# A change to a kernel

A Trainium2 kernel in raw Bass. Each change is traced through the code before it is run; then its result is given, and at the end why.

## The inputs

From the reference program:

~~~python
D_MODEL = 1024
BATCH = 1
SEQ = 512
DEPTH = 1
DEC_BATCH = 1
DEC_SEQ = 32
PAST_LEN = 256
CHUNK = 64
D_CONV = D_MODEL // 2
CONV_A_W = 3
D_SSD = D_MODEL // 2
SSD_HEAD_DIM = 64
SSD_HEADS = D_SSD // SSD_HEAD_DIM
SSD_GROUPS = 2
SSD_HPG = SSD_HEADS // SSD_GROUPS
SSD_STATE = 128
SSD_CONV_W = 4
XBC_DIM = D_SSD + 2 * SSD_GROUPS * SSD_STATE
IN_SIZES = (D_CONV, D_CONV, D_CONV, D_SSD, XBC_DIM, SSD_HEADS)
IN_DIM = sum(IN_SIZES)
D_MIX = D_CONV + D_SSD
N_MEM = 256
MEM_HEADS = 4
MEM_HEAD_DIM = D_MODEL // MEM_HEADS
D_ATT = MEM_HEADS * MEM_HEAD_DIM
PEER_HEADS = 8
N_KEYS = 128
N_EXPERTS = N_KEYS * N_KEYS
PEER_TOPK = 16
PEER_DK = 256
PEER_DK_HALF = PEER_DK // 2
PEER_BLOCK = 128
EPS = 1e-6
kernel_name = "hybrid_stream_conv_ssd_peer_step"
~~~

The reference program's inputs, by name, type and shape:

~~~text
x_prompt: float32 [1, 512, 1024]
x_sample: float32 [1, 32, 1024]
mem_prompt: float32 [1, 256, 1024]
cache_conv_a: float32 [1, 1, 2, 512]
cache_conv_ssd: float32 [1, 1, 3, 1024]
state_ssd: float32 [1, 1, 8, 64, 128]
cache_mem_k: float32 [1, 1, 256, 4, 256]
cache_mem_v: float32 [1, 1, 256, 4, 256]
ln_mix_w: float32 [1, 1024]
w_in: float32 [1, 1024, 3080]
conv_a_w: float32 [1, 3, 512]
conv_s_w: float32 [1, 4, 1024]
conv_s_b: float32 [1, 1024]
dt_bias: float32 [1, 8]
a_log: float32 [1, 8]
d_skip: float32 [1, 8]
ssd_norm_w: float32 [1, 512]
w_out: float32 [1, 1024, 1024]
ln_mem_w: float32 [1, 1024]
mem_norm_w: float32 [1, 1024]
w_mq: float32 [1, 1024, 1024]
w_mk: float32 [1, 1024, 1024]
w_mv: float32 [1, 1024, 1024]
w_mo: float32 [1, 1024, 1024]
ln_ffn_w: float32 [1, 1024]
w_pq: float32 [1, 1024, 2048]
sub_keys: float32 [1, 8, 2, 128, 128]
u_tab: float32 [1, 16384, 1024]
v_tab: float32 [1, 16384, 1024]
final_norm_w: float32 [1024]
~~~

## The kernel

This version passes the check below. Parts that the changes do not touch are left out, as marked.

~~~python
from contextlib import ExitStack
import numpy as np
import concourse.bass as bass
from concourse import mybir
ALU = mybir.AluOpType
ACT = mybir.ActivationFunctionType
AXX = mybir.AxisListType.X
F32 = mybir.dt.float32
U32 = mybir.dt.uint32
P = 128
D = 1024
DC = D // P
SEQ, SAM = 512, 32
NT = 5
NP = SEQ // P
DCONV, DSSD, XBC = 512, 512, 1024
HS, HP, NS = 8, 64, 128
NMEM, MH, MD = 256, 4, 256
PH, NK, TOPK = 8, 128, 16
# ... lines 20 to 22 left out
BW = 256
NW = 3
# ... lines 25 to 27 left out
OH_TOK = 4
# ... lines 29 to 32 left out
SR = 3
HRING = 24
# ... lines 35 to 50 stand in the diff
        for part in ("s1", "s2", "s3", "s4"):
            s += [(part, t)]
            if part in ("s2", "s3"):
                s += [(part + "b", t)]
            s += between[n]
            n += 1
        if t >= NP - 1:
            s += [("ho", t - NP + 1)]
    return s
def dense(g):
    s = []
    if g == 0:
        s += [("const",)]
# ... lines 64 to 70 stand in the diff
            s += [("memn", "gc v".split().index(b))]
    s += [("keep", g, "u"), ("keep", g, "x0")]
    s += [("ca", g, 0), ("ca", g, 1), ("in", g, "x1", 0), ("ca", g, 2), ("in", g, "x1", 1), ("ca", g, 3), ("cs", g, 0),
# ... lines 74 to 120 stand in the diff
    return DVE_US.get(x[0], 0.0)
def rt(t, h):
    return [("rt", t, h, k) for k in range(4)]
def soft(t):
    return [("sme", t), ("smd", t)]
def merged(a, b):
    s, na, nb = [], 0, 0
    while na < len(a) or nb < len(b):
        if nb == len(b) or na < len(a) and nb * len(a) >= na * len(b):
            s.append(a[na])
            na += 1
        else:
            s.append(b[nb])
            nb += 1
    return s
def batches(t):
    s = []
    for k in range(0, P // OH_TOK, 2):
        s += [("oh", t, k), ("oh", t, k + 1), ("gb", t, k), ("gb", t, k + 1)]
    return s
# ... lines 141 to 147 stand in the diff
            slots += [("d", i, k)] + [("v", i - 1, 0)] * (i > 0 and k == 1) + [("v", i - 1, k)] * (i > 0 and k > 0)
            slots += [("leave", 0)] * (i == PH + 1 and k == 1) + [("leave", 3)] * (i == 2 * PH + 1 and k == 1)
# ... lines 150 to 205 stand in the diff
    pace = lambda x: dve_us(x) if x[0] in ("d", "v", "add", "final") else 0.0
    total, used, nlk = sum(pace(x) for x in extra), 0.0, HRING
# ... lines 208 to 226 left out
def jobs_of(seg):
# ... lines 228 to 239 left out
    if k == "kt":
        return [(seg, "A" if seg[1:3] != (0, 0) else "D")]
    if k == "sc":
# ... lines 243 to 249 stand in the diff
    if k == "s2":
        return [(("ab", seg[1], 0), "A"), (("ab", seg[1], 1), "A")]
# ... lines 252 to 260 left out
JOBS = [j for seg in PLAN for j in jobs_of(seg)]
SEQN = {k: n for n, (k, _) in enumerate(JOBS)}
# ... lines 263 to 269 left out
ROUTED = {s[1:3]: n for n, s in enumerate(x for x in PLAN if x[0] == "rt" and x[3] == 3)}
SOFTS = [s[1] for s in PLAN if s[0] == "sme"]
# ... lines 272 to 278 stand in the diff
    BLOCKS += [("w_in", 1536 + BW * q, ("z", _g, q, _l)) for q in range(2)]
    if _g == 0:
        BLOCKS += [(w, BW * q, ("kv", kv, q, 1)) for kv, w in enumerate(("w_mk", "w_mv")) for q in range(4)]
# ... lines 282 to 285 left out
BLOCK_AT = {b: i for i, b in enumerate((w, c, k[1] if k[0] != "kv" else 0) for w, c, k in BLOCKS)}
# ... lines 287 to 297 left out
def build_program(nc, a, o):
    ctx = ExitStack()
    with ctx:
        def sb(name, shape, dt=F32):
            return ctx.enter_context(nc.sbuf_tensor(name, shape, dt))
        def sem(name):
            return ctx.enter_context(nc.semaphore(name))
        X = sb("X", [P, NT, D])
        XN = sb("XN", [P, NT, D])
        ident = sb("ident", [P, P])
# ... lines 308 to 311 left out
        VB = sb("VB", [P, 3 * HS])
# ... lines 313 to 319 left out
        EARLY = sb("EARLY", [P, 1024])
        M = sb("M", [P, 33224])
        PT_ = sb("PEER", [P, 5960])
        PSB = ctx.enter_context(nc.psum_tensor("PSB", [P, 8, 512], F32))
# ... lines 324 to 333 left out
        DTV = cut(EARLY, 512, 8, 3 * HS)
        SMT, WDT, OC = EARLY[:, 704:704 + SM_ROWS], cut(EARLY, 816, DC, HS), EARLY[:, 880:944]
        E3, EX, HX, HU = EARLY[:, 944:968], EARLY[:, 968:992], cut(EARLY, 992, 8, 3), cut(EARLY, 1016, 4, 2)
        RING, SCO, ARO = 6144, 14336, 18432
        def ar(off, *shape):
            return cut(M, ARO + off, *shape)
        WB = cut(M, 0, NW, DC, BW)
# ... lines 341 to 343 left out
        SCA = cut(M, SCO, 2, 2 * PH * NK)
        STG = cut(M, SCO, 2, P, CH_TOK)
        ACC = XN[:, 0, :]
# ... lines 347 to 361 stand in the diff
        CBM = ar(9160, 2, P)
        Y = ar(9416, HS, HP)
        T1 = ar(9928, HS, HP)
# ... lines 365 to 376 left out
        KB = [ar(4096, 2, D), ar(6144, 2, D)]
        VV = ar(4096, 2, 2, D)
        KTB = ar(8192, 2, DC, NMEM)
# ... lines 380 to 386 stand in the diff
            n = int(np.prod(shape))
            v = PT_[:, g_[0]:g_[0] + n]
# ... lines 389 to 404 left out
        SCS = take_(2, 256)
# ... lines 406 to 409 left out
        TT = take_(2, 3, P)
        OHF = take_(2 * OH_TOK * 2 * P)
        OH = [cut(OHF, k * OH_TOK * 2 * P, OH_TOK, 2, P) for k in range(2)]
# ... lines 413 to 416 left out
        kb_in, vv_in, sk_in, gain_in = map(sem, "kb_in vv_in sk_in gain_in".split())
        w_in = [sem(f"w_in{i}") for i in range(NW)]
        const_step, const_ok = sem("const_step"), sem("const_ok")
        pe_done = sem("pe_done")
# ... lines 421 to 423 left out
        xs_done = sem("xs_done")
        conv_done, silu_done, kept = sem("conv_done"), sem("silu_done"), sem("kept")
        oc_done, outs = sem("oc_done"), sem("outs")
        sp_nx, sp_e, sp_u, sp_l, ea_done, dta_done = map(sem, "sp_nx sp_e sp_u sp_l ea_done dta_done".split())
        da_done, dec_done, ex_done, le_done, m_done, xdt_done, xdd_done, hst_done, y_done = map(
            sem, "da_done dec_done ex_done le_done m_done xdt_done xdd_done hst_done y_done".split())
        ya_done, mx_done, p_done = map(sem, "ya_done mx_done p_done".split())
        topk_step, topk_done, lg_done, exps_done, gates_step, gates_done = map(
            sem, "topk_step topk_done lg_done exps_done gates_step gates_done".split())
        relaid_x, relaid_s = sem("relaid_x"), sem("relaid_s")
        ua_in, va_in = [sem(f"ua_in{r}") for r in range(RR)], [sem(f"va_in{r}") for r in range(RR)]
        u_used, v_added, gelu_done, w_done = map(sem, "u_used v_added gelu_done w_done".split())
# ... lines 436 to 453 stand in the diff
            eng.wait_ge(ev[OWNER[key]], ORD[key] + 1)
        def bank_of(key):
            return PSB[:, SEQN[key] % NB, :]
        def bc(ap, shape):
            return ap.broadcast_to(shape)
# ... lines 459 to 462 left out
        def wait_routed(eng, t):
            eng.wait_ge(topk_done, routed_up_to(t))
        def score_at(t, b):
            if t < 2:
                return SCA[:, t, 512 * b:512 * (b + 1)]
# ... lines 468 to 474 stand in the diff
            sp.dma_start(WB[:, i % NW], a[name][0, :, col:col + BW].rearrange("(c p) n -> p c n", p=P)).then_inc(w_in[i % NW], 16)
# ... lines 476 to 478 left out
        def _(sp):
# ... lines 480 to 482 left out
            for name, r, pat in (("ln_mix_w", SM_MIX, "l (c p) -> (l c) p"), ("mem_norm_w", SM_MEMN, "l (c p) -> (l c) p"),
# ... lines 484 to 487 left out
                src = a[name].rearrange(pat, p=P)
# ... lines 489 to 495 left out
            for i, name in enumerate(("dt_bias", "a_log", "d_skip")):
                sp.dma_start(VB[:, i * HS:(i + 1) * HS], a[name].broadcast_to([P, HS])).then_inc(vec_in, 16)
            for i in range(NW, len(BLOCKS)):
                name, col, key = BLOCKS[i]
                if i == BLOCK_AT[("w_in", 1536, 0)]:
                    for t in range(2, NP):
                        sp.dma_start(X[:, t, :], xp[t]).then_inc(x_in[t], 16)
                    sp.dma_start(X[0:SAM, NP, :], a["x_sample"].rearrange("b p d -> (b p) d")).then_inc(x_in[NP], 16)
                    sp.dma_start(GAIN[:, :], a["ln_ffn_w"].broadcast_to([P, D])).then_inc(gain_in, 16)
                if i == BLOCK_AT[("w_mq", 2 * BW, 0)]:
                    wait_drained(sp, ("kv", 0, 3, 1))
                    sp.dma_start(o["mk"].rearrange("l b (t p) h d -> p (l b t) (h d)", p=P), K0).then_inc(outs, 16)
# ... lines 508 to 513 stand in the diff
                    for j, dst in enumerate(("st_p", "st_s")):
# ... lines 515 to 534 stand in the diff
            yp = o["y_prompt"].rearrange("b (t p) d -> (b t) p d", p=P)
            ublocks = a["u_blocks"]
            vblocks = a["v_tab"].rearrange("l (b p) d -> (l b) p d", p=P)
            def u_block(b):
                if b >= SR:
                    sp.wait_ge(lk_done, b - SR + 1)
                sp.dma_start(UBLK[:, b % SR], ublocks[b]).then_inc(ublk_in[b % SR], 16)
            def v_block(b):
                if b >= SR:
                    sp.wait_ge(vd_done, b - SR + 1)
                sp.dma_start(VBLK[:, b % SR], vblocks[b]).then_inc(vblk_in[b % SR], 16)
# ... lines 546 to 550 left out
            def leave(t):
                sp.wait_ge(y_norm, FINALS.index(t) + 1)
                dst = yp[t] if t < NP else o["y_sample"].rearrange("b p d -> (b p) d")
                sp.dma_start(dst, X[0:rows(t), t, :]).then_inc(y_out, 16)
            sp.wait_ge(xs_done, SCALED.index(("norm", 2, NP)) + 1)
            for q in range(1, 4):
                sp.dma_start(XN[q * SAM:(q + 1) * SAM, NP, :], XN[0:SAM, NP, :]).then_inc(relaid_x, 16)
            wait_job(sp, BLOCKS[-3][2])
            u_block(0)
            u_block(1)
            wait_job(sp, BLOCKS[-2][2])
            u_block(2)
            v_block(0)
            wait_job(sp, BLOCKS[-1][2])
            v_block(1)
            v_block(2)
            wait_drained(sp, ("sc", NP, 3))
            for q in range(4):
                sp.dma_start(SCS[q * SAM:(q + 1) * SAM, :, :].rearrange("p h k -> p (h k)"),
                             score_at(NP, q)).then_inc(relaid_s, 16)
            for seg in PLAN:
                if seg[0] == "lk" and seg[1] + SR < NBLK:
# ... lines 573 to 642 left out
        def _(pe):
# ... lines 644 to 654 left out
            def transposes(key, parts, n=P):
                b = open_job(key)
                for c, src in enumerate(parts):
                    k = src.shape[0]
                    last = pe.transpose(b[0:n, c * P:c * P + k], src, ident[0:k, 0:k])
                done(last)
# ... lines 661 to 670 left out
            def turn(ph, t):
# ... lines 672 to 700 left out
            def oc():
# ... lines 702 to 705 left out
            def kt(g, st, q):
                if q == 0:
# ... lines 708 to 714 stand in the diff
                if t == TG[group(t)][0]:
# ... lines 716 to 718 left out
                cs, lt = loc(t, 3), TG[g].index(t)
# ... lines 720 to 741 left out
            def s3(t):
                n, st, cs = rows(t), int(t == NP), loc(t, 3)
# ... lines 744 to 779 left out
            def q_(g, m):
                if m == 0:
                    wait_drained(pe, ("xt", 1, TG[g][-1], 1))
                feature_major(("q", g, m), use_block("w_mq", BW * (m // 2), g), m % 2, XTg[g], NG[g])
            def a1(t):
# ... lines 785 to 791 stand in the diff
                    for h in range(2):
# ... lines 793 to 797 left out
            def a2(t):
                g, n, st = group(t), rows(t), int(t == NP)
# ... lines 800 to 803 left out
                wait_drained(pe, ("pt", t, 1))
# ... lines 805 to 811 stand in the diff
                        h = (4 * q + c) // 2
# ... lines 813 to 816 left out
            def mo(g, q, t):
                if q == 0:
                    wait_drained(pe, ("ot", t, 1))
# ... lines 820 to 823 left out
            def pq(g, m):
# ... lines 825 to 827 left out
            def sc(t, b4):
# ... lines 829 to 837 left out
            nbank = [0]
            def small_bank():
                n = nbank[0]
                nbank[0] += 1
                if n >= 2:
                    pe.wait_ge(g_out, n - 1)
                return PSB[:, 6 + n % 2, :]
            settled = []
            def settle():
                if not settled:
                    for key, _ in JOBS[-NB:]:
                        wait_drained(pe, key)
                    settled.append(True)
            def tt(t):
# ... lines 852 to 865 stand in the diff
                    bank = open_job(("gb", t, n))
# ... lines 867 to 874 stand in the diff
                if ("gb", t, n) not in SMALL:
# ... lines 876 to 878 left out
            def lk(b):
                settle()
                if b == 0:
                    pe.wait_ge(xd_done, 2)
                if b >= 2:
                    pe.wait_ge(h_done, b - 1)
                pe.wait_ge(ublk_in[b % SR], 16 * (b // SR + 1))
# ... lines 886 to 909 left out
        def _(act):
            def begin(key):
                wait_job(act, key)
                return bank_of(key)
            def drained(ins):
                ins.then_inc(ev["A"], 1)
# ... lines 916 to 924 left out
            def norm(ph, t):
# ... lines 926 to 931 left out
            def turn(ph, t):
# ... lines 933 to 941 left out
            def in_(g, b, m):
                if OWNER[("in", g, b, m)] == "D":
                    return
                dst, base, hist = {"gc": (U, 0, 2), "gb": (GB, 0, 0), "x0": (XB, 0, 3), "x1": (XB, 4, 3)}[b]
# ... lines 946 to 958 left out
            def cs(g, c):
# ... lines 960 to 976 left out
            def s2(t):
                n = rows(t)
                wait_drained(act, ("ac", t))
                for k in range(2):
# ... lines 981 to 985 left out
                    drained(last)
# ... lines 987 to 994 left out
            def ho(k):
                if k == 0:
# ... lines 997 to 1007 stand in the diff
                g = group(t)
                for u in TG[g]:
                    wait_drained(act, ("xt", 2, u, 1))
                act.copy(XN[:, t, :].rearrange("p (c n) -> p c n", c=DC), XTg[g][:, :, loc(t)]).then_inc(xd_done, 1)
            def a1(t):
                n, o4 = rows(t), (pos(t) % 2) * MH
                if t != TG[group(t)][0]:
                    wait_job(act, ("pt", ORDER[pos(t) - 1], 1))
# ... lines 1016 to 1035 left out
            def pq(g, m):
                drained(act.copy(QPg[g][:, m, :], begin(("pq", g, m))[:, 0:NG[g]]))
            def sc(t, b4):
                if (t, b4) == (3, 0):
                    act.wait_ge(xs_done, SCALED.index(("norm", 2, NP)) + 1)
                if (t, b4) == (3, 2):
                    act.wait_ge(outs, 16 * 8)
                b = begin(("sc", t, b4))
                drained(act.copy(score_at(t, b4), b[0:rows(t), :]))
# ... lines 1045 to 1048 left out
            def gelu(i):
                par = i % 2
                act.wait_ge(u_used, (i + 1) * TOPK)
# ... lines 1052 to 1058 stand in the diff
                    act.wait_ge(wr_done, b - HRING + 1)
                act.activation(HR[:, b % HRING, :], PSB[:, 4 + b % 2, 0:2 * P], ACT.Gelu).then_inc(h_done, 1)
            def oh(t, n):
                d = DENSE.index(t)
                m, c = d * P // OH_TOK + n, n * OH_TOK
                act.wait_ge(hot_done, m + 1)
                for j in range(OH_TOK):
                    first = OH[m % 2][:, j, 0, :]
                    last = act.activation(first, first, ACT.Copy, scale=TT[:, d, 2, c + j:c + j + 1])
                last.then_inc(oh_done, 1)
            def gb(t, n):
# ... lines 1070 to 1110 left out
        def _(dve):
            def begin(key):
                wait_job(dve, key)
                return bank_of(key)
            def drained(ins):
                ins.then_inc(ev["D"], 1)
# ... lines 1117 to 1129 left out
            def const():
# ... lines 1131 to 1134 left out
                drained(dve.tensor_copy(HST[:, 1, :], b))
                dve.memset(HST[:, 0, :], 0.0).then_inc(hst_done, 1)
            def norm(ph, t):
# ... lines 1138 to 1142 left out
                                             op0=ALU.mult, op1=ALU.mult).then_inc(xs_done, 1)
                    return
# ... lines 1145 to 1152 stand in the diff
                rs = inv_rms(("memn", t), P)
                dve.tensor_scalar(MEM[:, t, :], MEM[:, t, :], rs, None, ALU.mult).then_inc(xs_done, 1)
                for q in range(2):
                    scaled_drain(("mt", t, q), MT[:, 4 * q:4 * q + 4, t * P:(t + 1) * P], SM_MEMN + 4 * q, P)
# ... lines 1157 to 1171 stand in the diff
                if b == "v":
# ... lines 1173 to 1176 left out
                    drained(last)
# ... lines 1178 to 1181 left out
                drained(last)
# ... lines 1183 to 1185 left out
            def keep(g, b):
# ... lines 1187 to 1197 stand in the diff
                    last.then_inc(oc_done, 1)
                else:
                    link(last)
            def ca(g, c):
                if c == 0:
                    wait_block(g, "gb")
# ... lines 1204 to 1209 left out
                dve.tensor_tensor(GB[:, c, 0:ln], GB[:, c, 0:ln], acc, ALU.mult).then_inc(ya_done, 1)
                dve.wait_ge(ya_done, 4 * g + c + 1)
            def cs(g, c):
                ln = LX[g] - 3
                w = lambda k: SMT[:, SM_CS + 8 * k + c:SM_CS + 8 * k + c + 1]
# ... lines 1215 to 1224 stand in the diff
                    link(dve.scalar_tensor_tensor(out=acc, in0=XB[:, c, k:k + ln], scalar=w(k), in1=acc, op0=ALU.mult, op1=ALU.add))
                dve.scalar_tensor_tensor(out=acc, in0=XB[:, c, 3:3 + ln], scalar=w(3), in1=acc, op0=ALU.mult, op1=ALU.add).then_inc(conv_done, 1)
            def dt(g):
                w, nt = HS * len(TG[g]), len(TG[g])
                r = lambda k: DTV[:, k, 0:w]
# ... lines 1230 to 1240 stand in the diff
                dve.tensor_scalar(r(3), r(2), 1.0, None, ALU.add).then_inc(sp_u, 1)
                dve.wait_ge(sp_u, g + 1)
# ... lines 1243 to 1257 left out
            def oc():
                drained(dve.tensor_copy(OCT[:, :], begin(("oc",))[0:64, 0:P]))
            def kt(g, st, q):
# ... lines 1261 to 1289 left out
            def s3(t):
                n, g, st = rows(t), group(t), int(t == NP)
# ... lines 1292 to 1296 left out
            def s3b(t):
                n, g, st = rows(t), group(t), int(t == NP)
# ... lines 1299 to 1315 left out
            def residual(kind):
                def add(g, q, t):
                    n = rows(t)
                    b = begin((kind, g, q, t))
                    xs = X[0:n, t, q * BW:(q + 1) * BW]
                    drained(dve.tensor_tensor(xs, b[0:n, 0:BW], xs, ALU.add))
# ... lines 1322 to 1333 left out
            def routing(t, hd):
                base = ROUTED[(t, hd)] * TOPK_LINKS
                src = (SCS[:, hd, :] if t == NP else score_at(t, hd // 2)[:, 256 * (hd % 2):256 * (hd % 2) + 256]).rearrange("p (a b) -> p a b", a=2)
# ... lines 1337 to 1423 left out
            def add(i, s):
                t, par, n = step_tile(i), i % 2, i * TOPK + s
                ring_in(dve, va_in, i, s)
                if s == 0:
                    dve.wait_ge(w_done, i + 1)
                row, w = VA[:, s % RR, :], WT[:, par, s:s + 1]
                if n == 2 * PH * TOPK:
                    dve.tensor_scalar(ACC, row, w, None, ALU.mult).then_inc(v_added, 1)
                    return
                acc = ACC if t == NP else X[:, t, :]
                if n:
                    dve.wait_ge(v_added, n)
                dve.scalar_tensor_tensor(out=acc, in0=row, scalar=w, in1=acc, op0=ALU.mult, op1=ALU.add).then_inc(v_added, 1)
# ... lines 1437 to 1440 left out
            def last_adds(i):
                weigh(i)
# ... lines 1443 to 1458 stand in the diff
                    x = X[0:SAM, NP, hf * 512:(hf + 1) * 512]
                    last = dve.tensor_tensor(x, PSB[0:SAM, 6 + hf, :], x, ALU.add)
                last.then_inc(closed, 1)
# ... lines 1462 to 1471 stand in the diff
                        dve.wait_ge(oh_used, SMALL.index(before) + 1)
                    else:
                        wait_job(dve, before)
                hot = OH[m % 2]
                whole = [P, OH_TOK, 2, P]
                keys = TT[:, d, 0:2, c:c + OH_TOK].rearrange("p a k -> p k a")
                dve.tensor_tensor(hot, bc(iota[:, :].unsqueeze(1).unsqueeze(1), whole), bc(keys.unsqueeze(3), whole),
                                  ALU.is_equal).then_inc(hot_done, 1)
# ... lines 1480 to 1514 left out
def kernel(**inputs):
# ... lines 1516 to 1520 left out
    arrays, ins, outs = {}, {}, {}
    given = dict(inputs)
    given["u_blocks"] = _np.asarray(inputs["u_tab"]).reshape(NBLK, P, DC, P).transpose(0, 3, 2, 1)
    for name in _INS:
        arr = _np.ascontiguousarray(given[name])
        arrays[f"in_{name}"] = arr
        ins[name] = nc.dram_tensor(f"in_{name}", arr.shape, _mybir.dt.from_np(arr.dtype), kind="ExternalInput").ap()
    for name, shape in _OUTS:
        outs[name] = nc.dram_tensor(f"out_{name}", shape, _mybir.dt.float32, kind="ExternalOutput").ap()
# ... lines 1530 to 1532 left out
~~~

## The check

Each version is built for the chip and then run in the instruction-level simulator with its race detector on. The run must end, and the outputs must be finite and agree with the reference within bounds. A version can fail by a data race, a semaphore race, a deadlock, NaN or inf, wrong values, a read of memory that it has not written, or a refusal by the build. The simulator fills memory that was never written with NaN and refuses most reads of bytes that still belong to an earlier tile.

## Change 1, to the kernel above

~~~diff
--- before.py
+++ after.py
@@ -35,16 +35,19 @@
 WRING = 4
 SM_MIX, SM_MEMN, SM_LMEM, SM_SSD, SM_CA, SM_CS, SM_CB, SM_HA, SM_HS = 0, 8, 16, 24, 28, 40, 72, 80, 88
 SM_ROWS = 112
-TG = [[0, 1], [2, 3, 4]]
-ORDER = TG[0] + TG[1]
-NG = [2 * P, 2 * P + SAM]
+TG = [[0], [1, 2], [3, 4]]
+LAST = len(TG) - 1
+ORDER = TG[0] + TG[1] + TG[2]
+WG = [P, 2 * P, P]
+NG = [P, 2 * P, P + SAM]
 DENSE = [1, 2]
 def rows(t):
     return P if t < NP else SAM
 def group(t):
-    return int(t in TG[1])
+    return [t in tiles for tiles in TG].index(True)
 def pos(t):
     return ORDER.index(t)
+KV_A, KV_B, KV_C = 3, 7, 11
 def soft_chain(tiles, between):
     s, n = [], 0
     for t in tiles:
@@ -64,7 +67,7 @@
         for t in TG[0]:
             s += [("norm", 0, t), ("turn", 0, t)]
     else:
-        s += [("turn", 0, t) for t in TG[1]]
+        s += [("turn", 0, t) for t in TG[g]]
     for b in ("gc", "v", "gb", "x0"):
         s += [("in", g, b, m) for m in range(4)]
         if g == 0 and b in ("gc", "v"):
@@ -74,47 +77,47 @@
           ("in", g, "x1", 2), ("cs", g, 1), ("in", g, "x1", 3), ("dt", g), ("keep", g, "x1"), ("cs", g, 2)]
     z = [("z", g, q, t) for t in TG[g] for q in range(2)]
     for c in range(3, 8):
-        n = int(g == 0 or c < 5)
-        s += z[:n] + [("cs", g, c)]
-        z = z[n:]
+        s += z[:int(c < 5)] + [("cs", g, c)]
+        z = z[int(c < 5):]
+    between = z
     if g == 0:
-        s += z
         between = [("kv", kv, q, mt) for kv in range(2) for q in range(4) for mt in range(2)]
-        s += soft_chain(TG[0], [between[2 * k:2 * k + 2] for k in range(8)])
-    else:
-        s += soft_chain(TG[1], [[], z[0:1], z[1:2], [], [], z[2:3], z[3:4], [], [], [], [], []]) + [("oc",)]
+    s += soft_chain(TG[g], [between[:KV_A], between[KV_A:KV_B], between[KV_B:KV_C], between[KV_C:]] if g == 0 else [[], z[0:1], z[1:2], [], [], [], [], []])
+    if g == LAST:
+        s += [("oc",)]
     s += [("o", g, q, t) for q in range(4) for t in TG[g]]
     s += [("norm", 1, t) for t in TG[g]]
     if g == 0:
         s += [("kt", 0, 0, q) for q in range(4)]
     s += [("turn", 1, t) for t in TG[g]]
     s += [("q", g, m) for m in range(4)]
-    s += [("kt", 1, st, q) for st in range(2 * g) for q in range(4)]
+    s += [("kt", g, st, q) for st in range(g) for q in range(4)]
     s += [("q", g, m) for m in range(4, 8)]
     for i, t in enumerate(TG[g]):
         s += [("a1", t)] + ([("a2", TG[g][i - 1])] if i else [])
     s += [("a2", TG[g][-1])]
     s += [("mo", g, q, t) for q in range(4) for t in TG[g]]
     s += [("norm", 2, t) for t in TG[g]] + [("sk", g, q) for q in range(4)] + [("turn", 2, t) for t in TG[g]]
-    s += [("keep_x", DENSE[g])]
-    if g == 0:
-        s += [("norm", 0, t) for t in TG[1]]
-    early = TG[1] if g else [0]
+    s += [("keep_x", t) for t in TG[g] if t in DENSE]
+    if g < LAST:
+        s += [("norm", 0, t) for t in TG[g + 1]]
     for m in range(16):
         s += [("pq", g, m)]
         if m % 4 == 0 and m:
-            s += [("sc", t, m // 4 - 1) for t in early]
-    s += [("sc", t, 3) for t in early]
-    if g == 0:
-        s += [("sc", 1, b) for b in range(4)]
+            s += [("sc", t, m // 4 - 1) for t in TG[g]]
+    s += [("sc", t, 3) for t in TG[g]]
     return s
 PE_US = {"const": 1.0, "turn": 1.3, "memn": 1.6, "in": 4.2, "q": 4.2, "pq": 4.2, "z": 3.8, "o": 3.8, "mo": 3.8, "kv": 3.8, "s1": 4, "s2": 6,
          "s3": 8, "s4": 3, "a1": 7, "a2": 6, "sc": 0.9, "kt": 0.6, "sk": 0.6, "dt": 3, "tt": 0.4, "gb": 1.2}
 DVE_US = {"turn": 1.4, "memn": 2.4, "in": 0.3, "ca": 2.1, "cs": 2.2, "dt": 3.5, "s1": 2.6, "s2": 2.4, "s3": 4.8, "s4": 1.4, "o": 0.45, "mo": 0.45,
           "a1": 3.8, "norm": 1.2, "keep": 0.3, "rt": 1.9, "smd": 0.8, "tt": 0.6, "oh": 1.25, "d": 1.3, "v": 1.3, "final": 1.3, "add": 22.0}
-EARLY_STEPS = 5
-G0_STEPS = 2
+SLOT_SHARE = 3
+LK_EVERY, AFTER, BEFORE_W = 3, 5, 12
 LONG = ("in", "z", "o", "q", "mo", "pq")
+def pe_us(x):
+    if x[0] in ("in", "q", "pq"):
+        return (2.2, 3.9, 2.7)[x[1]]
+    return PE_US.get(x[0], 0.0)
 def dve_us(x):
     if x[0] == "turn" and x[1] == 2:
         return 0.0
@@ -141,7 +144,7 @@
 def plan():
     work = dense(0)
     lead = work.index(("sc", 0, 0)) + 1
-    out, work = work[:lead], work[lead:] + dense(1)
+    out, work = work[:lead], [work[lead:] + dense(1), dense(2)]
     slots = []
     for i in range(GSTEPS):
         for k in range(TOPK):
@@ -150,56 +153,53 @@
             slots += [("final", 0)] * (i == 2 * PH and k == 1) + [("final", 3)] * (i == 2 * PH + 1 and k == 8)
         slots += [("ge", i)]
     slots += [("add", GSTEPS - 1)]
-    step = lambda i: slots.index(("d", i, 0))
-    one, early, mid, last = step(1), step(3), step(EARLY_STEPS), step(EARLY_STEPS + G0_STEPS)
     first = [x for h in range(PH) for x in rt(0, h)] + soft(0)
-    second = [x for h in range(PH) for x in rt(1, h)] + soft(1)
-    extra = first[:4] + merged(first[4:], slots[:one]) + merged(second, slots[one:early])
-    extra += [("tt", 1)] + merged(batches(1), slots[early:mid])
-    late_slots, slots = slots[mid:last], slots[last:]
+    one = slots.index(("d", 1, 0))
+    extra = first[:4] + merged(first[4:], slots[:one]) + slots[one:]
+    hot = [x for t in DENSE for h in range(PH) for x in rt(t, h)]
+    hot = [hot[:4 * PH] + soft(1) + hot[4 * PH:] + soft(2), batches(1) + batches(2)]
     t_pe = t_dve = 0.0
-    gone, held, late, odd = set(out), [], [], 0
-    for w in work:
-        if w[0] in LONG:
-            out += held
-            t_pe += sum(PE_US["gb"] for x in held if x[0] == "gb")
-            held = []
-        while (extra or late) and w[0] in LONG and t_dve < t_pe:
-            odd += 1
-            if late and (odd % 2 or not extra):
-                out.append(late.pop(0))
-                t_dve += dve_us(out[-1])
-                continue
-            if not extra:
-                break
-            x = extra[0]
-            if x[0] == "rt" and ("sc", x[1], x[2] // 2) not in gone:
-                break
-            if x[0] == "oh" and held:
-                break
-            extra.pop(0)
-            if x[0] in ("gb", "tt"):
-                held.append(x)
-                if x[0] == "tt":
+    gone, held = set(out), []
+    for part in range(2):
+        if part == 1:
+            n_slots = (len(hot[0]) + len(hot[1]) // 2) // SLOT_SHARE
+            n_first = n_slots * len(hot[0]) // (len(hot[0]) + len(hot[1]) // 2)
+            later = extra[n_slots:]
+            extra = merged(hot[0], extra[:n_first]) + [("tt", 1), ("tt", 2)] + merged(hot[1], extra[n_first:n_slots])
+        for w in work[part]:
+            if w[0] in LONG:
+                out += held
+                t_pe += sum(PE_US["gb"] for x in held if x[0] == "gb")
+                held = []
+            while extra and w[0] in LONG and t_dve < t_pe:
+                x = extra[0]
+                if x[0] == "rt" and ("sc", x[1], x[2] // 2) not in gone:
                     break
-                continue
-            out.append(x)
-            t_dve += dve_us(x)
-        out.append(w)
-        gone.add(w)
-        t_pe += PE_US.get(w[0], 0.0)
-        t_dve = max(t_dve, t_pe - 10) + dve_us(w)
-        if w[0] == "sc" and w[1] == NP and w[2] < 3:
-            late += rt(2, 2 * w[2]) + rt(2, 2 * w[2] + 1)
+                if x[0] in ("oh", "tt") and held:
+                    break
+                extra.pop(0)
+                if x[0] in ("gb", "tt"):
+                    held.append(x)
+                    continue
+                out.append(x)
+                t_dve += dve_us(x)
+            out.append(w)
+            gone.add(w)
+            t_pe += pe_us(w)
+            t_dve = max(t_dve, t_pe - 10) + dve_us(w)
     out += held
     ahead = [("lk", b) for b in range(HRING)]
-    out += merged(merged(late, extra), ahead[:4]) + merged(rt(2, 6) + rt(2, 7), ahead[4:8]) + ahead[8:9] + soft(2)
-    out += ahead[9:10] + late_slots[:3] + [("tt", 2)]
-    g0, n = [], P // OH_TOK
-    for k in range(0, n, 2):
-        g0 += [("oh", 2, k), ("oh", 2, k + 1)] + ahead[10 + k * 13 // n:10 + (k + 2) * 13 // n] + [("gb", 2, k), ("gb", 2, k + 1)]
-    g0 += ahead[23:]
-    out += merged(g0, late_slots[3:])
+    n = len(extra) // (HRING - AFTER)
+    k = 0
+    for n, x in enumerate(extra):
+        while k < min(HRING - AFTER, n // LK_EVERY):
+            out.append(ahead[k])
+            k += 1
+        out.append(x)
+    out += ahead[k:]
+    slots = later
+    out += slots[:BEFORE_W]
+    slots = slots[BEFORE_W:]
     one, two = slots.index(("d", PH + 1, 0)), slots.index(("d", PH + 3, 0))
     extra = merged([x for h in range(PH) for x in rt(3, h)] + soft(3), slots[:one])
     extra += merged([x for h in range(2) for x in rt(NP, h)] + soft(NP), slots[one:two]) + slots[two:]
@@ -243,7 +243,7 @@
         return [(seg, "A")]
     if k == "gb" and seg not in SMALL:
         return [(seg, "A")]
-    if k in ("dt", "o", "mo", "oc") or seg == ("tt", 1):
+    if k in ("dt", "o", "mo", "oc", "tt"):
         return [(seg, "D")]
     if k == "s1":
         return [(("tx", seg[1]), "A"), (("tb", seg[1]), "A"), (("ac", seg[1]), "D"), (("cb", seg[1]), "D")]
@@ -272,7 +272,7 @@
 def routed_up_to(t):
     return max(n for (u, _), n in ROUTED.items() if u == t) + 1
 BLOCKS = []
-for _g in range(2):
+for _g in range(len(TG)):
     _l = TG[_g][-1]
     BLOCKS += [("w_in", c + BW * h, ("in", _g, b, 2 * h + 1))
                for b, c in (("gc", 512), ("v", 1024), ("gb", 0), ("x0", 2048), ("x1", 2560)) for h in range(2)]
@@ -347,15 +347,16 @@
         HR = ar(0, HRING, 2 * P)
         GR = [ar(off, NCH, GRP, CH_TOK) for off in (12488, 6656, 8704)]
         WR = HST[:, :, :].rearrange("p a b -> p (a b)").rearrange("p (r n) -> p r n", r=WRING)
-        LU, LG, LX = [2 + 256, 2 + 256 + 2 + SAM], [256, 256 + 2 + SAM], [3 + 256, 3 + 256 + 3 + SAM]
-        U = ar(0, 4, LU[1])
+        own = [SAM * (NP in tiles) for tiles in TG]
+        LU, LG, LX = [[k + w + (k2 + n) * (n > 0) for w, n in zip(WG, own)] for k, k2 in ((2, 2), (0, 2), (3, 3))]
+        U = ar(0, 4, max(LU))
         HO = ar(0, 2, 512)
-        GB = ar(1168, 4, LG[1])
-        XB = ar(2328, 8, LX[1])
-        YBT = ar(4680, 4, NG[1])
+        GB = ar(1168, 4, max(LG))
+        XB = ar(2328, 8, max(LX))
+        YBT = ar(4680, 4, max(NG))
         ZS = ar(5832, 3, 512)
         XTK = ar(7368, HS, HP)
-        CT = ar(7368, 2, LX[1])
+        CT = ar(7368, 2, max(LX))
         XDT = ar(7880, HS, HP)
         XDD = ar(8392, HS, HP)
         BT = ar(8904, 256)
@@ -380,7 +381,6 @@
         QPg = [ar(0, 16, n) for n in NG]
         SKT = ar(4608, 16, P)
         SK = ar(6656, 16, P)
-        SCB = ar(6656, 4, 512)
         SCN = ar(8704, 4, 512)
         g_ = [0]
         def take_(*shape, u=False):
@@ -436,18 +436,19 @@
         ublk_in, vblk_in = [sem(f"ublk_in{r}") for r in range(SR)], [sem(f"vblk_in{r}") for r in range(SR)]
         lk_done, h_done, wr_done, vd_done = map(sem, "lk_done h_done wr_done vd_done".split())
         xd_done, oh_done, oh_used, g_out, closed = map(sem, "xd_done oh_done oh_used g_out closed".split())
-        hot_done, tt_done, tt_out, fold_done = map(sem, "hot_done tt_done tt_out fold_done".split())
+        hot_done, fold_done = map(sem, "hot_done fold_done".split())
         gs_out, gr_in = [sem(f"gs_out{r}") for r in range(2)], [sem(f"gr_in{r}") for r in range(GRING)]
         y_norm, y_out = sem("y_norm"), sem("y_out")
         def loc(t, gap=0):
             s0 = TG[group(t)].index(t) * P
             return slice(s0 + (gap if t == NP else 0), s0 + (gap if t == NP else 0) + rows(t))
         def segs(g, hist):
-            first = (slice(0, 256), slice(hist, hist + 256))
-            if g == 0:
+            w = WG[g]
+            first = (slice(0, w), slice(hist, hist + w))
+            if g < LAST:
                 return [first]
-            s0 = 256 + {0: 2, 2: 4, 3: 6}[hist]
-            return [first, (slice(256, 256 + SAM), slice(s0, s0 + SAM))]
+            s0 = w + {0: 2, 2: 4, 3: 6}[hist]
+            return [first, (slice(w, w + SAM), slice(s0, s0 + SAM))]
         def wait_job(eng, key):
             eng.wait_ge(pe_done, SEQN[key] + 1)
         def wait_drained(eng, key):
@@ -468,7 +469,7 @@
             if t == NP:
                 return SCN[0:SAM, b, :]
             if t == 2:
-                return SCB[:, b, :]
+                return OHF[:, 512 * b:512 * (b + 1)]
             return [GAIN[:, 0:512], GAIN[:, 512:1024], EARLY[:, 0:512], EARLY[:, 512:1024]][b]
         def load_block(sp, i):
             name, col, _ = BLOCKS[i]
@@ -508,6 +509,13 @@
                     wait_drained(sp, ("kv", 1, 3, 1))
                     sp.dma_start(o["mv"].rearrange("l b (t p) h d -> p (l b t) (h d)", p=P), V0).then_inc(outs, 16)
                 if i == BLOCK_AT[("w_mq", 2 * BW, 1)]:
+                    wait_job(sp, ("o", 1, 3, TG[1][-1]))
+                    sp.wait_ge(outs, 16 * 2)
+                    sp.dma_start(KB[0], o["mk"].rearrange("l b (t p) h d -> p (l b t) (h d)", p=P)).then_inc(kb_in, 16)
+                if i == BLOCK_AT[("w_mo", BW, 1)]:
+                    wait_job(sp, ("kt", 1, 0, 3))
+                    sp.dma_start(VV[:, 0], o["mv"].rearrange("l b (t p) h d -> p (l b t) (h d)", p=P)).then_inc(vv_in, 16)
+                if i == BLOCK_AT[("w_mq", 2 * BW, LAST)]:
                     wait_drained(sp, ("oc",))
                     for dst, r, k in (("ca_p", 0, 8), ("ca_s", 8, 8), ("cs_p", 16, 24), ("cs_s", 40, 24)):
                         sp.dma_start(o[dst].rearrange("l b k (c p) -> (l b k c) p", p=P), OCT[r:r + k, :]).then_inc(outs, 16)
@@ -515,20 +523,20 @@
                         wait_drained(sp, ("ho", j))
                         sp.dma_start(o[dst].rearrange("l b (x h) p n -> (h p) (l b x) n", h=2),
                                      HO[:, j].rearrange("p (x n) -> p x n", x=4)).then_inc(outs, 16)
-                    wait_job(sp, ("o", 1, 3, NP))
+                    wait_job(sp, ("o", LAST, 3, NP))
                     sp.wait_ge(outs, 16 * 8)
                     sp.dma_start(KB[0], o["mk"].rearrange("l b (t p) h d -> p (l b t) (h d)", p=P)).then_inc(kb_in, 16)
                     sp.dma_start(KB[1], a["cache_mem_k"].rearrange("l b (t p) h d -> p (l b t) (h d)", p=P)).then_inc(kb_in, 16)
-                if i == BLOCK_AT[("w_mo", BW, 1)]:
-                    wait_job(sp, ("kt", 1, 1, 3))
+                if i == BLOCK_AT[("w_mo", BW, LAST)]:
+                    wait_job(sp, ("kt", LAST, 1, 3))
                     sp.dma_start(VV[:, 0], o["mv"].rearrange("l b (t p) h d -> p (l b t) (h d)", p=P)).then_inc(vv_in, 16)
                     sp.dma_start(VV[:, 1], a["cache_mem_v"].rearrange("l b (t p) h d -> p (l b t) (h d)", p=P)).then_inc(vv_in, 16)
-                for g in range(2):
-                    if i == BLOCK_AT[(("w_mo", "w_pq")[g], 0, g)]:
+                for g in range(len(TG)):
+                    if i == BLOCK_AT[("w_pq" if g else "w_mo", 0, g)]:
                         if g == 0:
-                            wait_job(sp, ("o", 0, 3, 1))
+                            wait_job(sp, ("o", 0, 3, TG[0][-1]))
                         else:
-                            wait_drained(sp, ("ot", NP, 1))
+                            wait_drained(sp, ("ot", TG[g][-1], 1))
                         sp.dma_start(SK, a["sub_keys"].rearrange("l h s k d -> k (l h s) d")).then_inc(sk_in, 16)
                 wait_job(sp, BLOCKS[i - NW][2])
                 load_block(sp, i)
@@ -708,7 +716,7 @@
                     if g == 0:
                         wait_drained(pe, ("kv", 0, 3, 1))
                     else:
-                        pe.wait_ge(kb_in, 32)
+                        pe.wait_ge(kb_in, (0, 16, 48)[g])
                 src = K0 if g == 0 else KB[st]
                 transposes(("kt", g, st, q), [src[:, mc, (2 * q + j) * P:(2 * q + j + 1) * P] for j in range(2) for mc in range(2)])
             def s1(t):
@@ -785,7 +793,7 @@
                 g, n, st = group(t), rows(t), int(t == NP)
                 if t == TG[g][0]:
                     wait_drained(pe, ("q", g, 7))
-                    wait_drained(pe, ("kt", g, g, 3))
+                    wait_drained(pe, ("kt", g, max(g - 1, 0), 3))
                 kt_ = KT0 if g == 0 else KTB[:, st]
                 for hp in range(2):
                     b = open_job(("s", t, hp))
@@ -805,7 +813,7 @@
                 if g == 0:
                     wait_drained(pe, ("kv", 1, 3, 1))
                 else:
-                    pe.wait_ge(vv_in, 32)
+                    pe.wait_ge(vv_in, (0, 16, 48)[g])
                 for q in range(2):
                     b = open_job(("ot", t, q))
                     for c in range(4):
@@ -852,14 +860,7 @@
                 wait_routed(pe, t)
                 pe.wait_ge(gates_done, softs_before(t) + 1)
                 parts = [I12[:, t - 1, 0, :], I12[:, t - 1, 1, :], GATE[:, t, :, :].rearrange("p h k -> p (h k)")]
-                if t == 1:
-                    transposes(("tt", 1), parts)
-                    return
-                settle()
-                pe.wait_ge(g_out, nbank[0])
-                for k in range(3):
-                    last = pe.transpose(PSB[:, 7, k * P:(k + 1) * P], parts[k], ident[:, :])
-                last.then_inc(tt_done, 1)
+                transposes(("tt", t), parts)
             def gb(t, n):
                 m = DENSE.index(t) * P // OH_TOK + n
                 if ("gb", t, n) not in SMALL:
@@ -867,8 +868,6 @@
                 else:
                     settle()
                     bank = small_bank()
-                    if t == DENSE[1] and n == 0:
-                        pe.wait_ge(tt_out, 1)
                 pe.wait_ge(oh_done, m + 1)
                 for j in range(OH_TOK):
                     last = pe.matmul(bank[:, j * P:(j + 1) * P], OH[m % 2][:, j, 1, :], OH[m % 2][:, j, 0, :], start=True, stop=True)
@@ -997,11 +996,11 @@
                     act.wait_ge(ya_done, 8)
                 drained(act.copy(HO[:, k, :], begin(("ho", k))))
             def kt(g, st, q):
-                if g == 1:
+                if g:
                     b = begin(("kt", g, st, q)).rearrange("p (c m) -> p c m", c=2)
                     drained(act.copy(KTB[:, st, 2 * q:2 * q + 2, :], b))
             def q_(g, m):
-                if g == 1 and m == 0:
+                if g == LAST and m == 0:
                     act.wait_ge(outs, 16 * 8)
                 drained(act.copy(QTg[g][:, m, :], begin(("q", g, m))[:, 0:NG[g]]))
             def keep_x(t):
@@ -1052,7 +1051,7 @@
                 act.activation(GH[:, par, :], HID[:, par, :], ACT.Gelu).then_inc(gelu_done, 1)
             def lk(b):
                 if b == 0:
-                    wait_job(act, ("pq", 1, 15))
+                    wait_job(act, ("pq", LAST, 15))
                     act.wait_ge(xd_done, 2)
                 act.wait_ge(lk_done, b + 1)
                 if b >= HRING:
@@ -1145,8 +1144,8 @@
                 dve.tensor_scalar(XN[0:n, t, :], X[0:n, t, :], rs, None, ALU.mult).then_inc(xs_done, 1)
             def turn(ph, t):
                 n, g = rows(t), group(t)
-                if (ph, t) == (0, TG[1][0]):
-                    dve.wait_ge(xd_done, 1)
+                if (ph, t) == (0, TG[2][0]):
+                    dve.wait_ge(xd_done, 2)
                 for q in range(2 * (ph < 2)):
                     scaled_drain(("xt", ph, t, q), XTg[g][:, 4 * q:4 * q + 4, loc(t)], (SM_MIX, SM_LMEM)[ph] + 4 * q, n)
             def memn(t):
@@ -1157,15 +1156,16 @@
             def in_(g, b, m):
                 if b == "gc" and m == 0:
                     dve.wait_ge(const_ok, 2)
-                    if g == 1:
-                        dve.wait_ge(kept, 3)
-                        wait_job(dve, ("sc", 1, 3))
+                    if g:
+                        dve.wait_ge(kept, 3 * g)
+                        wait_job(dve, ("sc", TG[g - 1][-1], 3))
                     dve.tensor_copy(U[:, :, 0:2], HU[:, :, :])
                     last = dve.tensor_copy(XB[:, :, 0:3], HX[:, :, :])
-                    if g == 1:
-                        dve.tensor_copy(U[:, :, 258:260], SMT[:, SM_HA:SM_HA + 8].rearrange("p (k c) -> p c k", k=2))
-                        dve.tensor_copy(XB[:, :, 259:262], SMT[:, SM_HS:SM_HS + 24].rearrange("p (k c) -> p c k", k=3))
-                        last = dve.memset(GB[:, :, 256:258], 0.0)
+                    if g == LAST:
+                        w = WG[g]
+                        dve.tensor_copy(U[:, :, w + 2:w + 4], SMT[:, SM_HA:SM_HA + 8].rearrange("p (k c) -> p c k", k=2))
+                        dve.tensor_copy(XB[:, :, w + 3:w + 6], SMT[:, SM_HS:SM_HS + 24].rearrange("p (k c) -> p c k", k=3))
+                        last = dve.memset(GB[:, :, w:w + 2], 0.0)
                     link(last)
                 if OWNER[("in", g, b, m)] == "A":
                     return
@@ -1187,11 +1187,11 @@
                 wait_block(g, {"u": "v"}.get(b, b))
                 nk, c0, nc_, src, hist = (2, 0, 4, U, HU) if b == "u" else (3, {"x0": 0, "x1": 4}[b], 4, XB, HX)
                 s1_ = slice(c0, c0 + nc_)
-                if g == 0:
-                    dve.tensor_copy(hist[:, s1_, :], src[:, s1_, 256:256 + nk]).then_inc(kept, 1)
+                if g < LAST:
+                    dve.tensor_copy(hist[:, s1_, :], src[:, s1_, WG[g]:WG[g] + nk]).then_inc(kept, 1)
                     return
                 width = 4 if b == "u" else 8
-                for j, first in ((0 if b == "u" else 16, 256), (8 if b == "u" else 40, 256 + SAM + nk)):
+                for j, first in ((0 if b == "u" else 16, WG[g]), (8 if b == "u" else 40, WG[g] + SAM + nk)):
                     dst = OC[:, j:j + nk * width].rearrange("p (k c) -> p c k", k=nk)[:, s1_, :]
                     last = dve.tensor_copy(dst, src[:, s1_, first:first + nk])
                 if b == "x1":
@@ -1215,10 +1215,10 @@
                 if c >= 2:
                     dve.wait_ge(silu_done, 8 * g + c - 1)
                 wait_drained(dve, ("in", g, "x0" if c < 4 else "x1", c % 4))
-                if c == 4 and g == 1:
+                if c == 4 and g == LAST:
                     dve.wait_ge(oc_done, 1)
-                if c in (0, 4) and g == 0:
-                    dve.wait_ge(kept, 2 if c == 0 else 3)
+                if c in (0, 4) and g < LAST:
+                    dve.wait_ge(kept, 3 * g + (2 if c == 0 else 3))
                 acc = CT[:, c % 2, 0:ln]
                 link(dve.tensor_scalar(acc, XB[:, c, 0:ln], w(0), None, ALU.mult))
                 for k in (1, 2):
@@ -1230,11 +1230,13 @@
                 b = begin(("dt", g))
                 dve.wait_ge(vec_in, 48)
                 dve.wait_ge(const_ok, 2)
-                if g == 1:
-                    dve.tensor_tensor(DTV[0:SAM, 0, 2 * HS:3 * HS], b[0:SAM, 2 * HS:3 * HS], VB[0:SAM, 0:HS], ALU.add)
-                drained(dve.tensor_tensor(DTV[:, 0, 0:2 * HS].rearrange("p (t h) -> p t h", h=HS),
-                                          b[:, 0:2 * HS].rearrange("p (t h) -> p t h", h=HS),
-                                          bc(VB[:, 0:HS].unsqueeze(1), [P, 2, HS]), ALU.add))
+                full = WG[g] // P
+                if g == LAST:
+                    own = slice(full * HS, (full + 1) * HS)
+                    dve.tensor_tensor(DTV[0:SAM, 0, own], b[0:SAM, own], VB[0:SAM, 0:HS], ALU.add)
+                drained(dve.tensor_tensor(DTV[:, 0, 0:full * HS].rearrange("p (t h) -> p t h", h=HS),
+                                          b[:, 0:full * HS].rearrange("p (t h) -> p t h", h=HS),
+                                          bc(VB[:, 0:HS].unsqueeze(1), [P, full, HS]), ALU.add))
                 dve.wait_ge(ev["D"], ORD[("dt", g)] + 1)
                 dve.scalar_tensor_tensor(out=r(1), in0=r(0), scalar=-1.0, in1=r(0), op0=ALU.mult, op1=ALU.min).then_inc(sp_nx, 1)
                 dve.wait_ge(sp_e, g + 1)
@@ -1443,16 +1445,8 @@
                 for s in range(TOPK):
                     add(i, s)
             def tt(t):
-                if t == 1:
-                    b = begin(("tt", 1))
-                else:
-                    dve.wait_ge(tt_done, 1)
-                    b = PSB[:, 7, :]
-                last = dve.tensor_copy(TT[:, t - 1, :, :].rearrange("p a k -> p (a k)"), b[:, 0:3 * P])
-                if t == 1:
-                    drained(last)
-                else:
-                    last.then_inc(tt_out, 1)
+                b = begin(("tt", t))
+                drained(dve.tensor_copy(TT[:, t - 1, :, :].rearrange("p a k -> p (a k)"), b[:, 0:3 * P]))
             def fold():
                 dve.wait_ge(fold_done, 1)
                 for hf in range(2):
@@ -1462,10 +1456,9 @@
             def oh(t, n):
                 d = DENSE.index(t)
                 m, c = d * P // OH_TOK + n, n * OH_TOK
-                if n == 0 and d == 0:
-                    wait_drained(dve, ("tt", 1))
-                if n == 0 and d == 1:
-                    dve.wait_ge(tt_out, 1)
+                if n == 0:
+                    wait_drained(dve, ("tt", t))
+                    wait_routed(dve, DENSE[1])
                 if m >= 2:
                     before = ("gb", DENSE[d] if n >= 2 else DENSE[0], (n - 2) % (P // OH_TOK))
                     if before in SMALL:
~~~

### Trace

1. Hunks in order.
   - Constants: `TG` becomes [[0],[1,2],[3,4]], `LAST` = 2, `WG` = [128,256,128], `NG` = [128,256,160].
   - `dense`, `plan`: three groups, new interleaving of slots, `rt`, `tt`, `oh`, `gb`, `lk`.
   - `jobs_of`: both `tt` become D jobs. `BLOCKS`: three groups.
   - Buffers: `U`, `GB`, `XB`, `YBT`, `CT` sized by maxima; `SCB` goes, and scores of tile 2 go to `OHF`.
   - Semaphores `tt_done` and `tt_out` go.
   - SP: new group 1 loads of `KB[0]` and `VV[:, 0]`; `SK` loaded for three groups.
   - PE: `kb_in`, `vv_in` thresholds (0,16,48); `tt` by `transposes`.
   - ACT: `kt`, `q_`, `lk`. DVE: `turn`, `in_`, `keep`, `cs`, `dt`, `tt`, `oh`.

2. Sizes. `LU` = [130, 258, 2+128+34=164], `LG` = [128, 256, 162], `LX` = [131, 259, 166]. `U` ends at 1032, below `GB` at 1168. `GB` ends at 1168+1024=2192, below 2328. `XB` ends at 2328+2072=4400, below 4680. `YBT` ends at 4680+1024=5704, below 5832. `CT` is 518 words and crosses `XDT` at 7880 by 6; it was 588 words before. Within a group both orders there are conv before chain, and the chain input depends on the last silu. All fit.

3. Column offsets in the last group. `segs(2,3)` gives the sample at 128+6=134; history is copied to `w + 3:w + 6` = 131..133. Conv output column 131 reads 131..134, and `loc(NP,3)` starts at 128+3=131. For `U` the history is 130..131, data from 132; `GB` data starts at 130, and the memset covers 128..129. `keep` reads `WG[g] + SAM + nk`: 162 for `U` (164 wide), 163 for `XB` (166 wide). Prompt tails are 128.. of each. All agree.

4. History between groups. `keep` now writes `HU`/`HX` for g = 0 and 1, with `kept` reaching 3 and 6. `in_` waits `3 * g`: 3, 6. `cs` at c=0 waits 3g+2 (u and x0), at c=4 waits 3g+3. Group 1's waits are 5 and 6. Each is met by keeps earlier in the same DVE order. Closed.

5. `dt`. Group 0 writes 8 columns, group 1 writes 16, the last writes 8 for tile 3 and rows 0..31 of columns 8..15. Are rows 32..127 of those columns unwritten when `r(0)` reads all partitions? They hold tile 2's values from group 1. Those are finite, and sample uses have n=32.

6. `act.wait_ge(ya_done, 8)` in `ho` was not raised. `ya_done` is now 4 per group, 12 in all, so 8 is met within group 1. `HO` is `ar(0, 2, 512)`, over `U`. Can ACT write it while DVE still reads group 2's `U`? DVE executes `dve.wait_ge(ya_done, 4 * g + c + 1)`, up to 12, after each `ca`, and `keep(2,"u")` ends in `link(last)`. All precede the later `cs` convolutions in the DVE order; their `conv_done`, consumed by ACT's silu, precedes the chain that feeds `ho`. The stale count is redundant: ordering comes through DVE's own wait and then the conv-to-chain dependency. The body of ACT `cs` is left out, but `silu_done` shows that it follows `conv_done`.

7. Group 1 memory keys. SP at ("w_mq",512,1) waits `("o",1,3,2)` and `outs` ≥ 32. Exactly two DMAs have been given `outs` by then (`mk`, `mv`), so 32 means both landed. Then `KB[0]` is read back, `kb_in` = 16. The region 4096..6144 lay over `XB`, `YBT`, `ZS`; the finished `o` jobs come after the last reads of all three. PE's kt(1,0,0) comes after q m=0..3, which need only the first two w_mq blocks, so SP's wait on `o` cannot cycle. In the last group two more DMAs give 48, issued after `("o",2,3,NP)`; no increment can reach the 16 wait early. `vv_in` likewise: 16, then 48. The DMA for `VV[:, 0]` waits `("kt",1,0,3)`, the last reader of `KB[0]`; the PE reaches that before `a2`. Blocks i-3 waited there are `q` jobs, no cycle.

8. `a1` waits kt(g, max(g-1,0), 3): (0,0), (1,0), (2,1), each existing in `dense`. `jobs_of` gives A to all but (0,0), and ACT `kt` handles `if g`. `SK` for g ≥ 1 covers 6656..8704, over `VV[:, 1]` and the start of `KTB`; SP waits the drain of `("ot", TG[g][-1], 1)`, after both readers.

9. `outs` 16*8 in ACT `q_` only at LAST: `HO` and `OCT` are stored there: 2+4+2 = 8. In group 1 no `HO` exists, so no wait is needed. `sc(3,2)` still waits 128 before overwriting `EARLY`.

10. Reuse between groups. `in_` waits job sc(0,3), then sc(2,3), the final reader of `QPg` and `SKT`. ACT's `in` drains wait PE jobs issued after those, and matmuls complete in program order per the Trainium skill's TensorE page. `keep_x` copies tiles 1 and 2 from `XTg[1]`; the next writer is the DVE drain for turn(0,3), which waits `xd_done` ≥ 2. turn(0,1) follows group 0, where `keep_x` has no tile, and PE's in-order reads of `XTg[0]` cover it.

11. Tile 2 scores in `OHF`: 2*4*2*128 = 2048 words = 4*512, exact. ACT writes them in group 1. First overwrite is `hot` in `oh(1,0)`, now behind `wait_routed(dve, DENSE[1])`, all of tile 2's routing. The plan puts rt(1), rt(2), then `tt` 1 and 2, then `oh`, so that wait is on earlier DVE work. `STG`, which lies over `SCA`, is filled after `gb`, hence also after tiles 0 and 1 were routed. Any other user of `OHF` would be in lines left out.

12. `tt`. Both go through `open_job`/`begin`/`drained`, one bank each by `SEQN`. A tt job after `lk` would deadlock, as `settle` in `lk` waits until the last `NB` jobs are drained. Does it fall there? hot[0] holds 68 items at about 125 us, plus about 23 slots at 1.3: some 155 us. The LONG work of group 2 is about 195 us on PE, with about 45 us of dense DVE work in it and up to 10 us of slack at each non-LONG stretch. It fits closely. If it spills, `out += held` and the loop starting `lk` at n=3 matter. Leftover would have to reach three extra items before a `tt`. By the estimate tt is reached inside dense(2), but the margin is modest.

13. Held items: `oh` and `tt` break while `held` is non-empty, so tt(2) follows tt(1)'s flush, and every `oh` follows its `tt`. `gb` k, k+1 are flushed before the next `oh`, so `OH[m % 2]` reuse refers backward in the plan. No cycle.

14. Slots: part 0 uses roughly 5 steps, n_slots = (68+64)//3 = 44, then 12 more. Step 9 is not reached, so `slots.index(("d", PH + 1, 0))` exists. KV slices 3+4+4+5 = 16 and eight `between` entries for two tiles match `soft_chain`.

15. SP block order: `z` blocks precede kv or `w_o` in both plan and list; in groups 1 and 2 tile two's z jobs sit in the chain, before `o`. `HR` over `QPg[2]` is written after `lk_done`, hence after PE's last sc.

16. Weighing: no printed line gives a fault. The riskiest new access is tile 2's scores in `OHF`, closed by `wait_routed(dve, DENSE[1])`; next is `HO` over `U` under the stale `ya_done` count, closed by DVE's own wait up to 12. Remaining risk is in left-out lines and the place of `tt` in the plan. The forecast is a pass.

Verdict before the run: it passes the check (chance of passing: 73 in 100).

### Result

The version failed with a data race.

~~~text
RaceCondition: Single-core race (core 0)
WRITE(M) without proper synchronization with prior op WRITE(M) that updates w_in0 to 560, but this WRITE only waited on w_in0 >= 544. Both are SDMA packets (numbered per (queue, engine) ring, over the whole run, in the order their producers registered them): prior is packets on HWDGE queue of SP (qSPDynamicHW) engines 0,1,2,3,4,5,6,7,8,9,10,11,12,13,14,15 (#137 on engine 0); current is packets on HWDGE queue of SP (qSPDynamicHW) engines 0,1,2,3,4,5,6,7,8,9,10,11,12,13,14,15 (#142 on engine 0): same ring (engine 0), but no packet from #137 up to (not including) #142 carries DMB or WB, and a bit [cut]
Prior Instruction I-306 :  SP DMACopy wait:S[pe_done]>=356 out=[dt.float32@M_set:[[33224, 128], [256, 8], [1, 256]]] in=[dt.float32@in_w_pq_set+1536:[[2048, 128], [262144, 8], [1, 256]]] queue=qSPDynamicHW mode=Copy oob_is_err=True cce_op=AluOpType.bypass single_packet=False ant_dge_precooked=True  update:S[w_in0]+=16
Current Instruction I-314 :  SP DMACopy wait:S[pe_done]>=370 out=[dt.float32@M_set:[[33224, 128], [1, 1024]]] in=[dt.float32@in_u_blocks_set:[[1024, 128], [1, 1024]]] queue=qSPDynamicHW mode=Copy oob_is_err=True cce_op=AluOpType.bypass single_packet=False ant_dge_precooked=True  update:S[ublk_in0]+=16
~~~

## Trying a fix

The message sets I-306, the load of `w_pq` at column 1536 into `WB` slot 0 (`w_in0` to 560), against I-314, `u_block(0)`, which writes M from 0 with `w_in0` >= 544 known. Each group has 10+2+4+4+4+8 = 32 weight blocks and group 0 has 8 more: 72 before, 104 now. 72 is a multiple of `NW` = 3; 104 leaves 2. So `BLOCKS[-3]`, `[-2]`, `[-1]` (101, 102, 103) lie in slots 2, 0, 1 instead of 0, 1, 2. The first tail wait frees slot 2, yet slot 0 is overwritten. `for _g in range(len(TG))` set it off. Each pair of expert blocks needs the last weight job of its own slot: `[-2]`, `[-1]`, `[-3]`. The layout of the later pairs is likely, from their sizes and the old waits. The message is cut after its packet remark.

~~~diff
--- before.py
+++ after.py
@@ -564,11 +564,11 @@
             for q in range(1, 4):
                 sp.dma_start(XN[q * SAM:(q + 1) * SAM, NP, :], XN[0:SAM, NP, :]).then_inc(relaid_x, 16)
-            wait_job(sp, BLOCKS[-3][2])
+            wait_job(sp, BLOCKS[-2][2])
             u_block(0)
             u_block(1)
-            wait_job(sp, BLOCKS[-2][2])
+            wait_job(sp, BLOCKS[-1][2])
             u_block(2)
             v_block(0)
-            wait_job(sp, BLOCKS[-1][2])
+            wait_job(sp, BLOCKS[-3][2])
             v_block(1)
             v_block(2)
~~~

Block 102 is the last in slot 0, and its PE job waits for `w_in0` at 560, so waiting for that job orders `u_block(0)` and `u_block(1)` after the load and its reader. Block 103 does the same for slot 1; block 101's job is earlier in `pe_done`, so slot 2 is free by then. These waits need no expert block, so no cycle arises. The risk left is a later fault hidden until now, such as a `tt` job after the first `lk`; a pass is more likely. Chance of passing: 70 in 100.

The patched version passed the check.

The run confirms that the three rotated waits remove the reported race and that no other fault shows in the simulator; the patched version was not run on a chip. The patch cures the fault and keeps the whole change. It orders more than the fault requires: slot 2 is free first, yet `v_block(1)` and `v_block(2)` are issued last, behind the wait for block 103. Their place in slot 2, like that of the pair in slot 1, was inferred, since the lines that lay out `UBLK` and `VBLK` are left out. The 20 blocks per group that follow the `w_in` blocks (4+4+4+8) also stand in left-out lines. The message agrees with the count: 560 is 35 loads of 16 into slot 0, and the 35th is block 102, the next to last of `w_pq`, at column 1536. The indices still name the last block of each pair's own slot only while the block count leaves 2 after division by `NW`.

## Why change 1 failed

Two DMA writes to the same bytes are not ordered by a shared queue; the Trainium skill's DMA page says so. The second needs a wait that follows the first's full completion, here the job that reads the slot's last block. Before the change, a block count divisible by `NW` made the fixed tail indices name that block. A run on a chip could go wrong too: the two writes may land in either order, and the u data may arrive before PE has read the last block of slot 0.

The trace in hindsight. No step visited the preload. Step 1 recorded "`BLOCKS`: three groups", and step 15 compared only the order of z, kv and `w_o` blocks. The trace silently assumed that the untouched `wait_job(sp, BLOCKS[-3][2])` still matched slot 0; dividing the new block count by `NW` would have settled it. `WB = cut(M, 0, NW, DC, BW)` is 6144 words, the same as six expert blocks of 1024, and the staggered waits point to two blocks per slot. `u_block(2)` and `v_block(0)` likewise waited for block 102 although slot 1 holds block 103; that second pair is likely, as the message names only the first. Step 16's "no printed line gives a fault" was therefore false. Step 12 left the place of `tt` on a rough estimate, which did not close it, though the patched version passed with that placement.

To carry over. When a change alters the length of a list served round a ring, recompute the length modulo the ring size and check that every wait before the ring's memory is reused covers the last load and the last reader of its own slot. A wait that picks the tail by a fixed negative index is the first to recheck.
